# A change to a kernel

A Trainium2 kernel in Tile. Each change is traced through the code before it is run; then its result is given, and at the end why.

## The inputs

From the reference program:

~~~python
D_MODEL = 2048
BATCH = 1
SEQ = 512
DEPTH = 2
GRID_W = 64
CTX_LEN = 256
D_MIX = D_MODEL
MLA_V = 128
MLA_NOPE = 128
MLA_ROPE = 64
MLA_W = D_MIX // 2
MLA_HEADS = MLA_W // MLA_V
MLA_Q_RANK = 512
MLA_KV_RANK = 256
MLA_SCALE = (MLA_NOPE + MLA_ROPE) ** -0.5
MLA_QB = 128
LRU_W = D_MIX // 4
LRU_BLOCKS = 8
LRU_BW = LRU_W // LRU_BLOCKS
LRU_CONV = 4
LRU_C = 8.0
RET_HEADS = 4
RET_DH = 128
RET_W = RET_HEADS * RET_DH
RET_CHUNK = 128
RET_K_SCALE = RET_DH ** -0.5
ROPE_BASE = 10000.0
LN_EPS = 1e-5
RMS_EPS = 1e-6
ALPHA = (2 * DEPTH) ** 0.25
BETA = (8 * DEPTH) ** -0.25
SPLITS = (MLA_Q_RANK, MLA_KV_RANK, MLA_ROPE, MLA_W,
          LRU_W, LRU_W,
          RET_W, RET_W, RET_W, RET_W)
MIX_IN = sum(SPLITS)
kernel_name = 'hybrid_mla_rglru_retention_dit'
_drawn_inputs = setup_inputs
def setup_inputs(seed: int = 0) -> dict:
    key = jax.random.key(seed)
    ks = jax.random.split(key, 22)
    f32 = jnp.float32
    nrm = lambda k, shape, s: jax.random.normal(k, shape, f32) * s
    L = DEPTH
    u = jax.random.uniform(ks[17], (L, 2, LRU_W), f32, 0.9, 0.999)
    a0 = u ** (1.0 / LRU_C)
    lru_lambda = jnp.log(a0) - jnp.log1p(-a0)
    gamma0 = 1.0 - 2.0 ** (-5.0 - jnp.arange(RET_HEADS, dtype=f32))
    ret_decay = jnp.log(gamma0) - jnp.log1p(-gamma0) + nrm(ks[18], (L, 2, RET_HEADS), 0.05)
    return {
        'x': nrm(ks[0], (BATCH, SEQ, D_MODEL), 1.0),
        'c': nrm(ks[1], (BATCH, D_MODEL), 1.0),
        'ctx': nrm(ks[2], (BATCH, CTX_LEN, D_MODEL), 1.0),
        'c_ctx': nrm(ks[3], (D_MODEL,), 1.0),
        'w_ada': nrm(ks[4], (L, D_MODEL, 3 * D_MODEL), 0.5 * D_MODEL ** -0.5),
        'b_ada': nrm(ks[5], (L, 3 * D_MODEL), 0.02),
        'w_in': nrm(ks[6], (L, D_MODEL, MIX_IN), D_MODEL ** -0.5),
        'mla_q_norm_g': 1.0 + nrm(ks[7], (L, MLA_Q_RANK), 0.02),
        'mla_kv_norm_g': 1.0 + nrm(ks[8], (L, MLA_KV_RANK), 0.02),
        'mla_w_uq': nrm(ks[9], (L, MLA_Q_RANK, MLA_HEADS * (MLA_NOPE + MLA_ROPE)), MLA_Q_RANK ** -0.5),
        'mla_w_ukv': nrm(ks[10], (L, MLA_KV_RANK, MLA_HEADS * (MLA_NOPE + MLA_V)), MLA_KV_RANK ** -0.5),
        'lru_conv_w': nrm(ks[11], (L, LRU_CONV, LRU_W), LRU_CONV ** -0.5),
        'lru_conv_b': nrm(ks[12], (L, LRU_W), 0.02),
        'lru_w_r': nrm(ks[13], (L, 2, LRU_BLOCKS, LRU_BW, LRU_BW), LRU_BW ** -0.5),
        'lru_b_r': nrm(ks[14], (L, 2, LRU_W), 0.02),
        'lru_w_i': nrm(ks[15], (L, 2, LRU_BLOCKS, LRU_BW, LRU_BW), LRU_BW ** -0.5),
        'lru_b_i': nrm(ks[16], (L, 2, LRU_W), 0.02),
        'lru_lambda': lru_lambda,
        'ret_decay': ret_decay,
        'w_out': nrm(ks[19], (L, D_MIX, D_MODEL), BETA * D_MIX ** -0.5),
        'ln_g': 1.0 + nrm(ks[20], (L, D_MODEL), 0.02),
        'ln_b': nrm(ks[21], (L, D_MODEL), 0.02),
    }
def setup_inputs(seed=0):
    import zlib
    import numpy as np
    out = dict(_drawn_inputs(seed))
    spreads = {}
    factors = {'ctx': 3.165,
     'b_ada': 3.589,
     'mla_q_norm_g': 8.0,
     'mla_kv_norm_g': 8.0,
     'mla_w_uq': 8.0,
     'mla_w_ukv': 3.19,
     'lru_conv_b': 5.293,
     'lru_w_r': 3.268,
     'lru_b_r': 21.718,
     'lru_b_i': 8.0,
     'ret_decay': 21.992}
    for name, (base, spread) in spreads.items():
        noise = np.random.default_rng([zlib.crc32(name.encode()), seed]).standard_normal(out[name].shape)
        drawn = base * np.exp(spread * noise) if base else spread * noise
        out[name] = __import__('jax').numpy.asarray(drawn.astype(out[name].dtype))
    for name, factor in factors.items():
        out[name] = (out[name] * factor).astype(out[name].dtype)
    return out
~~~

## The kernel

This version passes the check below. Parts that the changes do not touch are left out, as marked.

~~~python
import math
from contextlib import ExitStack
import numpy as np
import concourse.bacc as bacc
import concourse.bass as bass
import concourse.tile as tile
from concourse import bass_utils, mybir
from concourse._compat import with_exitstack
F32 = mybir.dt.float32
F32R = mybir.dt.float32r
AF = mybir.ActivationFunctionType
OP = mybir.AluOpType
AX = mybir.AxisListType
P = 128
D = 2048
NK = D // P
DEPTH = 2
T_LAT = 512
T_CTX = 256
GRID_W = 64
ALPHA = (2 * DEPTH) ** 0.25
LN_EPS = 1e-5
RMS_EPS = 1e-6
MLA_SCALE = (128 + 64) ** -0.5
RET_SCALE = 128 ** -0.5
ROPE_BASE = 10000.0
TX = 1408
LATE = 8
EARLY = (5, 6)
SPLIT = 5
POOL = (1, 3, 4, 6, 7)
SLACK = [1.9, 0.3, -0.3, -0.5, 2.5]
RING = (16, 16, 16, 14, 12, 12, 8, 8)
KEEP = {"l": 10, "c": 4}
RANK = (2, 1, 0, 3)
ROOM = 1.8
NT = {"l": T_LAT, "c": T_CTX}
OFF = {"l": 0, "c": 512}
YORD = [8, 9, 10, 11, 12, 13, 14, 15, 0, 1, 2, 3, 4, 5, 6, 7]
PAR = {}
_n = 0
# ... lines 42 to 45 left out
NPAR = _n
RET_PERM = np.array([(m // 32) * 64 + b * 32 + m % 32
# ... lines 48 to 63 left out
def mcols(kind, j):
    c = COL0[kind]
    if kind in ("ret_q", "ret_k"):
        return c + j * P + RET_PERM
    return c + j * P + np.arange(P)
@with_exitstack
def hybrid_kernel(ctx: ExitStack, tc: tile.TileContext, a, out_l):
    nc = tc.nc
    ep = ctx.enter_context
    cst = ep(tc.tile_pool(name="cst", bufs=1))
    wst = ep(tc.tile_pool(name="wst", bufs=3))
    whl = ep(tc.tile_pool(name="whl", bufs=5))
    adp = ep(tc.tile_pool(name="adp", bufs=3))
    bigp = ep(tc.tile_pool(name="bigp", bufs=2))
    lp = ep(tc.tile_pool(name="lp", bufs=48))
    cp = ep(tc.tile_pool(name="cp", bufs=50))
    smp = ep(tc.tile_pool(name="smp", bufs=2))
    psA = ep(tc.tile_pool(name="psA", bufs=2, space=bass.MemoryType.PSUM))
    psB = ep(tc.tile_pool(name="psB", bufs=4, space=bass.MemoryType.PSUM))
    dr = ep(tc.tile_pool(name="dr", bufs=1, space=bass.MemoryType.DRAM))
    names = iter(range(10 ** 9))
    def nm(s):
        return f"{s}_{next(names)}"
    def LT(dt=F32):
        return lp.tile([P, 512], dt, name=nm("L"), tag="L")
    def CT(dt=F32):
        return cp.tile([P, 256], dt, name=nm("C"), tag="C")
    def ST(s, dt=F32):
        return LT(dt) if s == "l" else CT(dt)
    def BIG():
        return bigp.tile([P, 1552], F32, name=nm("big"), tag="big")
    def SM(w, tag, bufs=2):
        return smp.tile([P, w], F32, name=nm(tag), tag=tag, bufs=bufs)
# ... lines 97 to 100 left out
    def key(v):
        n = v.tensor.name
        return (n, v.offset) if n in halved else n
    def elems(v):
        return int(np.prod(v.shape[1:]))
    class Engine:
        def __init__(self, ns, fixed, per):
            self.ns, self.fixed, self.per, self.free, self.func = ns, fixed, per, 0.0, None
        def note(self, o, ins, func=None):
            ks = [key(v) for v in ins]
            t = max([clk[0], self.free, touch.get(key(o), 0.0)] + [ready.get(k, 0.0) for k in ks])
            t += self.fixed + self.per * max([elems(o)] + [elems(v) for v in ins])
            if func not in (None, AF.Copy, AF.Identity, AF.Square):
                func = AF.Exp if func == AF.Tanh else func
                t += 0.0 if func == self.func else 1.3
                self.func = func
            self.free = t
            ready[key(o)] = touch[key(o)] = t + 0.15
            for k in ks:
                touch[k] = max(touch.get(k, 0.0), t)
        def __getattr__(self, name):
            f = getattr(self.ns, name)
            def call(o, *a, **k):
                self.note(o, [v for v in (*a, *k.values()) if hasattr(v, "tensor")],
                          a[1] if name == "activation" else None)
                return f(o, *a, **k)
            return call
    V = Engine(nc.vector, 0.07, 0.00104)
    S = Engine(nc.scalar, 0.1, 0.00085)
    G = Engine(nc.gpsimd, 0.15, 0.0021)
    dma_free = [0.0]
    def fetch(o, i):
        nc.sync.dma_start(o, i)
        dma_free[0] = max(dma_free[0], clk[0]) + elems(o) * 512 / 360e3
        ready[key(o)] = dma_free[0] + 2.2
    act = S.activation
    tt = V.tensor_tensor
    ts = V.tensor_scalar
    stt = V.scalar_tensor_tensor
    def copyA(o, i):
        act(o, i, AF.Copy)
    def psum(pool, w, tag):
        t = pool.tile([P, w], F32, name=nm("p" + tag.lower()), tag=tag)
        touch[key(t)] = touch.get(ring[tag].pop(0), 0.0)
        ring[tag].append(key(t))
        return t
    def PA():
        return psum(psA, 1024, "A")
    def PB():
        return psum(psB, 512, "B")
    def pe_note(o, ins, dur):
        t = max([clk[0], 0.0 if key(o) in ready else touch.get(key(o), 0.0)]
                + [ready.get(key(v), 0.0) for v in ins])
        clk[0] = t + dur
        ready[key(o)] = clk[0] + 0.2
        for v in ins:
            touch[key(v)] = max(touch.get(key(v), 0.0), clk[0])
    def mm(o, w, r, **kw):
        n = r.shape[-1]
        full = r.dtype == F32
        pe_note(o, (w, r), max(n, 32) * (4 if full else 1) / 2400 / (4 if full and w.shape[-1] <= 32 else 1))
        nc.tensor.matmul(o, w, r, **kw)
    def transpose(o, i, k=P):
        pe_note(o, (i,), 0.11)
        nc.tensor.transpose(o, i, ident[0:k, 0:k])
    def pair(s):
        return ST(s, F32R), ST(s, F32R)
    def split(hi, lo, src):
        copyA(hi, src)
        tt(lo, src, hi.bitcast(F32), op=OP.subtract)
    def split_task(srcs):
        r = {s: pair(s) for s in srcs}
        for s in srcs:
            copyA(r[s][0], srcs[s])
        yield [r[s][0] for s in srcs]
        for s in srcs:
            tt(r[s][1], srcs[s], r[s][0].bitcast(F32), op=OP.subtract)
        return r
    class Weights:
        def __init__(self, srcs, packed):
            self.srcs, self.packed, self.n, self.st, self.hl = srcs, packed, 0, {}, {}
        def load(self, i):
            if i < len(self.srcs) and i not in self.st:
                st = wst.tile([P, 1024], F32, name=nm("ws"), tag="ws")
                fetch(st, self.srcs[i])
                self.st[i] = st
        def high(self, i):
            if i < 2 * len(self.srcs) and i not in self.hl:
                self.load(i // 2)
                hi = whl.tile([P, 512], F32R, name=nm("wh"), tag="wh")
                lo = whl.tile([P, 512], F32R, name=nm("wl"), tag="wl", bufs=4)
                o = (i % 2) * 512
                src = self.st[i // 2][:, o:o + 512]
                if i // 2 in self.packed:
                    src = src.rearrange("p (n k c) -> p n k c", n=2, c=64)
                    copyA(self.part(hi, 0), src[:, 0])
                else:
                    copyA(hi, src)
                self.hl[i] = [hi, lo, src]
        def low(self, i):
            if i in self.hl and self.hl[i][2] is not None:
                hi, lo, src = self.hl[i]
                if i // 2 in self.packed:
                    copyA(self.part(lo, 0), src[:, 1])
                    for n, t in enumerate((hi, lo)):
                        tt(self.part(t, 1), src[:, n], self.part(t, 0).bitcast(F32), op=OP.subtract)
                else:
                    tt(lo, src, hi.bitcast(F32), op=OP.subtract)
                self.hl[i][2] = None
        def part(self, t, n):
            return t.rearrange("p (k n c) -> p k n c", n=2, c=64)[:, :, n]
        def prepare(self, i):
            for k in range(5):
                self.high(i + k)
                if k < 4:
                    self.low(i + k)
        def get(self):
            i = self.n
            self.n += 1
            self.prepare(i)
            self.load((i + 5) // 2)
            self.load((i + 7) // 2)
            return self.hl.pop(i)[:2]
    bg, later, lanes = [], [], []
    done = set()
    banks = [4]
    def take(n):
        while banks[0] < n:
            yield 0.3
        banks[0] -= n
    def give(n):
        banks[0] += n
    def spawn(g, alone=False, behind=None):
        bg.append([g, clk[0], alone, behind])
    def defer(d, f):
        later.append((clk[0] + d, f))
    def when(d):
        if d is None:
            return clk[0]
        if isinstance(d, (int, float)):
            return clk[0] + d
        if isinstance(d, (list, tuple)):
            return max(when(v) for v in d)
        return ready.get(key(d), 0.0)
    def resume(lst, t):
        try:
            t[1] = when(next(t[0]))
        except StopIteration:
            lst.remove(t)
    agenda = []
    busy = [False]
    def step():
        while later and later[0][0] <= clk[0]:
            later.pop(0)[1]()
        if agenda:
            agenda[0].go(False)
            if agenda[0].done():
                agenda.pop()
        for t in list(bg[:1 if any(t[2] for t in bg[:2]) else 2]):
            for _ in range(4):
# ... lines 261 to 265 left out
    def flush():
        while later:
            later.pop(0)[1]()
    def drain():
        while bg:
            clk[0] += 0.5
            step()
    def mm3(pss, wa, wb, xs, first, last, pause=None):
        for ps, (xh, xl) in zip(pss, xs):
            mm(ps, wa, xh, start=first, stop=False)
            mm(ps, wa, xl, start=False, stop=False)
        if pause:
            pause()
        for ps, (xh, xl) in zip(pss, xs):
            mm(ps, wb, xh, start=False, stop=last)
    ident = cst.tile([P, P], F32, name="ident")
    fetch(ident, a["ident"])
    cvec = cst.tile([P, NK, 2], F32, name="cvec")
    fetch(cvec, a["cc"])
    par = cst.tile([P, DEPTH, NPAR], F32, name="par")
    fetch(par, a["par"])
    ones = cst.tile([P, P], F32, name="ones")
    V.memset(ones, 1.0 / P)
    one32 = cst.tile([P, 32], F32, name="one32")
    V.memset(one32, 1.0)
    cond = LT().rearrange("p (k c) -> p k c", c=32)
    V.memset(cond, 0.0)
    cond2 = cst.tile([P, NK, 2], F32, name="cond2")
    act(cond2, cvec, AF.Silu)
    V.tensor_copy(cond[:, :, 0:2], cond2)
    lns = cst.tile([P, 1], F32, name="lns")
    V.memset(lns, math.log(RET_SCALE))
    tiny = cst.tile([P, 1], F32, name="tiny")
    V.memset(tiny, 1e-35)
    ada = [cst.tile([P, 48, 2], F32, name=f"ada{l}") for l in range(DEPTH)]
    GB = [cst.tile([P, 2, 2, NK], F32, name=f"gb{l}") for l in range(DEPTH)]
    spt = cst.tile([P, 16 * DEPTH], F32, name="spt")
    def pv(l, k, i, n=1):
        o = PAR[k][0] + i
        return par[:, l, o:o + n]
    class Ada:
        def __init__(self, order):
            self.todo = [(cbs, n, q) for cbs in order for n in range(len(cbs)) for q in range(8)]
            self.w, self.n, self.nl = {}, 0, 0
        def load(self, i, slot):
            while self.nl < min(i, len(self.todo)):
                cbs, n, q = self.todo[self.nl]
                w = slot()
                fetch(w, a["wada"][cbs[n], :, q * 512:(q + 1) * 512])
                self.w[self.nl] = w
                self.nl += 1
        def steps(self, slot, ahead):
            cbs = self.todo[self.n][0]
            bank = PB()
            ps, pt = bank[:, 0:256], bank[:, 256:512]
            for n in range(len(cbs)):
                for q in range(0, 8, 2):
                    self.load(self.n + ahead, slot)
                    for g in range(4):
                        w = self.w[self.n + g // 2]
                        mm(ps[32 * g:32 * g + 32, n * 256:n * 256 + 256], cond[:, 2 * q + g, :],
                           w[:, (g % 2) * 256:(g % 2) * 256 + 256], start=(q == 0), stop=(q == 6),
                           tile_position=(0, 32 * g))
                    for _ in range(2):
                        self.w.pop(self.n)
                        self.n += 1
                    self.load(self.n + ahead, slot)
                    yield 0
            ev = LT()[:, 0:256]
            copyA(ev, ps)
            yield 3
            for k in range(2 * len(cbs)):
                transpose(pt[:, k * P:(k + 1) * P], ev[:, k * P:(k + 1) * P])
            yield 0
            for n, cb in enumerate(cbs):
                v = pt[:, n * 256:n * 256 + 256].rearrange("p (k g r) -> p k r g", k=2, g=4)[:, :, 0:2, :]
                o = ada[0][:, 2 * cb:2 * cb + 2, :]
                V.tensor_reduce(o, v, axis=AX.X, op=OP.add)
                tt(o, o, pv(0, "b_ada", 2 * cb, 2).unsqueeze(2).to_broadcast([P, 2, 2]), op=OP.add)
    def ada_rest(blocks):
        todo = [(i, k) for i in range(len(blocks)) for k in range(NK)]
        w = {}
        def load(n):
            if n < len(todo):
                i, k = todo[n]
                w[n] = adp.tile([P, 512], F32, name=nm("aw"), tag="aw")
                fetch(w[n], a["wadb"][i, k])
        for n in range(3):
            load(n)
        yield w[0]
        for i, (l, b) in enumerate(blocks):
            cs = 1 if l == DEPTH - 1 and b >= 8 else 2
            acc = [adp.tile([P, 512], F32, name=nm("acc"), tag=f"acc{c}", bufs=1) for c in range(cs)]
            for k in range(NK):
# ... lines 360 to 367 left out
                del w[n]
                load(n + 3)
                if n + 1 in w:
                    yield w[n + 1]
# ... lines 372 to 380 left out
            n = 64 * cs
            copyA(acc[0][0:n, 0:256], ps[0:n, 0:256])
            give(1)
            yield acc[0]
# ... lines 385 to 401 left out
    def g_block(j, n):
        ts(GB[0][:, :, 0, j:j + n], ada[0][:, 16 + j:16 + j + n, :].rearrange("p k i -> p i k"), 1.0, None, op0=OP.add)
    def b_block(j, n):
        V.tensor_copy(GB[0][:, :, 1, j:j + n], ada[0][:, j:j + n, :].rearrange("p k i -> p i k"))
    def gb_block(l, j, n):
        for i in range(2):
            G = GB[l][:, i, 0, j:j + n]
            B = GB[l][:, i, 1, j:j + n]
            sc = ada[l][:, 16 + j:16 + j + n, i]
            sh = ada[l][:, j:j + n, i]
            ts(G, sc, 1.0, None, op0=OP.add)
            tt(B, G, pv(l - 1, "ln_b", j, n), op=OP.mult)
            tt(B, B, sh, op=OP.add)
            tt(G, G, pv(l - 1, "ln_g", j, n), op=OP.mult)
    def gt_block(l, cs):
        ts(ada[l][:, 32:48, 0:cs], ada[l][:, 32:48, 0:cs], 1.0 / ALPHA, None, op0=OP.mult)
        done.add(("gt", l))
# ... lines 419 to 424 left out
        tt(e3, v, q3, op=OP.min)
# ... lines 426 to 429 left out
        tt(s, s, e, op=OP.mult)
        tt(r, s, s, op=OP.mult)
# ... lines 432 to 437 left out
        tt(acc, acc, s, op=OP.mult)
        ts(q, q, 0.0, None, op0=OP.max)
        tt(spt, q, acc, op=OP.add)
    def rsq(v, w):
        r, t = SM(w, "rsq_r"), SM(w, "rsq_t")
        act(t, v, AF.Sqrt)
        yield t
        V.reciprocal(r, t)
        tt(t, r, r, op=OP.mult)
        tt(t, t, v, op=OP.mult)
        ts(t, t, -0.5, 1.5, op0=OP.mult, op1=OP.add)
        tt(r, r, t, op=OP.mult)
        return r
    def fold(src, T):
        n = T // P
        ps = PB()
        for t in range(n):
            transpose(ps[:, t * P:(t + 1) * P], src[:, t * P:(t + 1) * P])
        o = SM(n, "fold")
        V.tensor_reduce(o, ps[:, :T].rearrange("p (t f) -> p t f", f=P), axis=AX.X, op=OP.add)
        return o
    def spread(col, n):
        ps = PB()
        for t in range(n):
            transpose(ps[:, t * P:(t + 1) * P], col[:, t:t + 1].to_broadcast([P, P]))
        return ps
    class Stat:
        def __init__(self, T, parts):
            self.T = T
            self.s, self.sd, self.qd, self.sq = (v[:, 0:T] for v in parts)
            self.r, self.m = self.s, self.sq
        def part(self, c):
            return Stat(c.stop - c.start, [v[:, c] for v in (self.s, self.sd, self.qd, self.sq)])
        def add(self, j, z):
            T = self.T
# ... lines 473 to 507 left out
        def norm(self, z, pool=True):
            tt(z, z, self.r, op=OP.mult)
            (G if pool else V).tensor_tensor(z, z, self.m, op=OP.subtract)
    def dram(name, n, w, dt=F32):
        return [dr.tile([P, w], dt, name=f"{name}{i}", tag=f"{name}{i}") for i in range(n)]
# ... lines 513 to 515 left out
    def store(o, i, d=2.0):
        defer(max(ready.get(key(i), 0.0) - clk[0], 0.0) + 0.2, lambda: nc.sync.dma_start(o, i))
    def spill_y(i, s, yh, yl):
        store(yd[s, "h"][i], yh.bitcast(F32))
        store(yd[s, "l"][i], yl.bitcast(F32))
    x = {}
    def xget(s, k):
        while (s, k) not in x:
            clk[0] += 0.5
            step()
        return x[s, k]
    def x_high(l, s, j, z):
        i = 0 if s == "l" else 1
        xm, (xh, xl) = ST(s), pair(s)
        ts(xm, z, GB[l][:, i, 0, j:j + 1], GB[l][:, i, 1, j:j + 1], op0=OP.mult, op1=OP.add)
        copyA(xh, xm)
        return xm, xh, xl
    def x_low(s, j, xm, xh, xl):
        tt(xl, xm, xh.bitcast(F32), op=OP.subtract)
        x[s, j] = (xh, xl)
    OUT = [[(m, "lc" if m >= LATE else "l") for m in range(NK)] + [(m, "c") for m in range(LATE)],
           [(m, "l") for m in (*range(NK), *range(NK - SPLIT, NK))]]
    wsrc, packed = [], set()
    for l in range(DEPTH):
        wsrc += [a["wing"][l, j] for j in range(8)]
        tiles = iter(range(len(mtiles(l))))
        for kind, _ in mtiles(l):
# ... lines 543 to 550 left out
    W = Weights(wsrc, packed)
    def project(xs, segs):
        ps = PA()
        o = {s: ps[:, OFF[s]:OFF[s] + NT[s]] for s in segs}
        for b in range(4):
            wh, wl = W.get()
            for kk in range(4):
                k = 4 * b + kk
                c = slice(kk * P, (kk + 1) * P)
                mm3([o[s] for s in segs], wh[:, c], wl[:, c], [xs(s, k) for s in segs], k == 0, k == NK - 1, step)
                step()
        return o
# ... lines 563 to 576 left out
    def unpack(pss, s):
        z, b = ST(s), ST(s)
        copyA(b[0:64], pss[s][64:128])
        for h in (slice(0, 64), slice(64, 128)):
            tt(z[h], pss[s][0:64], b[0:64], op=OP.add)
        return z
    SHUF = [(i + 16) % 32 for i in range(32)]
    def rope(raw, cs):
        yield raw
        sw, sh = LT(), LT()
        V.stream_shuffle(sh, raw, SHUF)
        G.tensor_tensor(sw, raw, cs[0], op=OP.mult)
        tt(sh, sh, cs[1], op=OP.mult)
        yield sw, sh
        tt(raw, sw, sh, op=OP.add)
        yield raw
    def rope_tables(k):
        t = [cst.tile([P, 512], F32, name=nm("cs"), tag=f"cs{i}") for i in range(2)]
        for i in range(2):
            fetch(t[i], a["rope"][k, i])
        return t
    def psplit(src, s):
        hl = pair(s)
        split(hl[0], hl[1], src)
        return hl
    PAD = {"l": 0, "c": 516}
    def lru_pad(pss, b, scale=None):
        G.memset(b[:, 0:2], 0.0)
        G.memset(b[:, 514:518], 0.0)
        G.memset(b[:, 774:776], 0.0)
        for s in "lc":
            o = b[:, PAD[s] + 2:PAD[s] + 2 + NT[s]]
            if scale:
                tt(o, pss[s], scale[s], op=OP.mult)
            else:
                copyA(o, pss[s])
    def lru(l, j, pad, gate, segs):
        st = LT()
# ... lines 615 to 630 left out
        HALF = [slice(0, 64), slice(64, 128)]
# ... lines 632 to 708 left out
    def silu_tiles(pss):
        r = {}
        for s, ps in pss.items():
            r[s] = ST(s)
            act(r[s], ps, AF.Silu)
        return r
    def raw_tiles(pss):
        r = {}
        for s, ps in pss.items():
            r[s] = ST(s)
            copyA(r[s], ps)
        return r
# ... lines 721 to 734 left out
    def ret_qk_evac(pss):
        r = {}
        for s, ps in pss.items():
            if s == "l":
                r[s] = LT()
                copyA(r[s], ps)
            else:
                r[s] = psplit(ps, s)
        return r
    def ret_rope(t, cs):
        yield from rope(t["l"], cs)
        t.update((yield from split_task({"l": t["l"]})))
        yield t["l"][1]
        t["ok"] = True
    def ret_vt(raw, v):
        for s, z in list(raw.items()):
            yield z
            yield from take(1)
            pt = PB()
            for t in range(NT[s] // P):
                transpose(pt[:, t * P:(t + 1) * P], z[:, t * P:(t + 1) * P])
            yield pt
            v.update((yield from split_task({s: pt[:, :NT[s]]})))
            give(1)
        yield v["l"][1], v["c"][1]
        v["ok"] = True
    tbusy = [False]
    def ret_head(l, h, q, k, v, gate, segs):
# ... lines 763 to 765 left out
        T = yield from ret_decay(l, h)
# ... lines 767 to 780 left out
            def pv_out(last):
                i, p, v = pend.pop(0)
                for a, b in ((0, 0), (0, 1), (1, 0)):
                    mm(po[:, :n], v[a], p[b], start=(i == 0 and a + b == 0), stop=(last and a == 1))
# ... lines 785 to 873 left out
    def kr_task(t, cs, kr):
        yield from rope(t["l"], cs)
        kr.update((yield from split_task({"l": t["l"]})))
        kr["c"] = t["c"]
    def small_proj(w, off, xs, segs, pause):
        ps = PA()
        n = len(xs)
        wh, wl = w
        for k in range(n):
            c = slice(off + k * P, off + (k + 1) * P)
            mm3([ps[:, OFF[s]:OFF[s] + NT[s]] for s in segs], wh[:, c], wl[:, c],
                [xs[k][s] for s in segs], k == 0, k == n - 1)
            pause()
        return {s: ps[:, OFF[s]:OFF[s] + NT[s]] for s in segs}
    KEYS = [("l", 0), ("l", 1), ("l", 2), ("l", 3), ("c", 0), ("c", 1)]
    class Attention:
        def __init__(self, l, qn, kvn, kr, cs, qsegs, yl):
            self.qn, self.kvn, self.kr, self.cs, self.qsegs = qn, kvn, kr, cs, qsegs
            self.prj = [{} for _ in range(4)]
            self.units = []
            for pr in range(4):
                for i in range(2):
                    for s in qsegs:
                        share = {}
                        self.units += [Unit(self, pr, i, s, hf, share, yl if pr == 3 else None)
                                       for hf in range(NT[s] // 256)]
            self.steps = [(pr, n) for pr in range(4) for n in range(8)]
            self.iS, self.iT, self.iV = (0, 0), (0, 0), 0
            self.a = 2
            self.posts, self.count = [], iter(range(10 ** 9))
        def after(self, t, g, urgent=False):
            self.posts.append((not urgent, t, next(self.count), g))
# ... lines 906 to 941 left out
        def split_out(self, o, n, pss):
            r = yield from split_task(pss)
            self.a += 1
            o[n] = r
        def split_values(self, o, k, ps):
            r = yield from split_task({"l": ps})
            give(1)
            o[k] = r["l"]
# ... lines 950 to 986 left out
        def scores(self):
            n, qi = self.iS
            self.a -= 1
            self.units[n].scores(qi)
            self.iS = (n, 1) if qi == 0 else (n + 1, 0)
        def turn(self):
            n, kp = self.iT
            banks[0] -= 1
            self.units[n].turn(kp)
            self.iT = (n, kp + 1) if kp + 1 < self.units[n].parts() else (n + 1, 0)
        def values(self):
            banks[0] -= 1
            self.units[self.iV].values()
            self.iV += 1
        def fill(self):
            self.project(*self.steps.pop(0))
        def go(self, wait):
            self.poll()
            o = self.options()
            if o:
                t = min((max(t, clk[0]), k, i) for i, (t, k, _) in enumerate(o))
                if t[0] <= clk[0]:
                    o[t[2]][2]()
                    return True
            if wait:
                ts_ = [v[0] for v in o] + [p[1] for p in self.posts]
                clk[0] = max(min(ts_) if ts_ else 0.0, clk[0] + 0.05)
            return False
        def done(self):
            return self.iV == len(self.units) and not self.posts
    class Unit:
        def __init__(self, at, pr, i, s, hf, share, keep):
            self.at, self.o, self.h, self.s, self.hf, self.i = at, at.prj[pr], 2 * pr + i, s, hf, i
            self.keys = KEYS if s == "l" else KEYS[4:]
            self.ksegs = "lc" if s == "l" else "c"
            self.off = {"l": 0, "c": 512 if s == "l" else 0}
            self.share, self.keep = share, keep
            self.normal, self.pt = [], {}
        def prepared(self):
            ks = [self.i, 3 + self.i, ("r", self.i)]
            if any(k not in self.o for k in ks):
                return None
            kn, q, qr = (self.o[k] for k in ks)
            return max(when([v for s in self.ksegs for v in kn[s]]), when(q[self.s]), when(qr[self.s]))
# ... lines 1031 to 1047 left out
        def softmax(self, ps, qi):
            nkey = len(self.keys) * P
            sc = ps[:, :nkey]
            sm = smp.tile([P, 4], F32, name=nm("soft"), tag="soft", bufs=4)
# ... lines 1052 to 1061 left out
        def turn(self, kp):
            pt = PB()
            for kk in range(2):
                for qi in range(2):
                    src = qi * 768 + (2 * kp + kk) * P
                    transpose(pt[:, kk * 256 + qi * P:kk * 256 + (qi + 1) * P], self.P[:, src:src + P])
            self.at.after(ready[key(pt)], self.turned(kp, pt))
        def turned(self, kp, pt):
            r = yield from split_task({"l": pt})
            give(1)
            self.pt[kp] = r["l"]
        def parts(self):
            return len(self.keys) // 2
        def complete(self):
            vs = [(ks, kt // 2) for ks, kt in self.keys[::2]]
            if len(self.pt) < self.parts() or any(v not in self.o for v in vs):
                return None
            return max(when(list(self.pt[kp])) for kp in self.pt) or 1e-9
# ... lines 1080 to 1110 left out
    def y_load(s, i, y):
        yh, yl = pair(s)
        fetch(yh.bitcast(F32), yd[s, "h"][i])
        fetch(yl.bitcast(F32), yd[s, "l"][i])
        y[i] = (yh, yl)
    def yget(y, i):
        while i not in y:
            clk[0] += 0.5
            step()
        return y[i]
    def out_proj(l, y, stats):
        zs = {s: [] for s in stats}
        held = []
        def xs(s, k):
            if k == 2 and held:
                stats[held[0][0]].add(0, held.pop(0)[1])
            return yget(y[s], YORD[k])
# ... lines 1128 to 1148 left out
        for m, segs in OUT[l]:
# ... lines 1150 to 1155 left out
            for s in segs:
                i = 0 if s == "l" else 1
                stt(z[s], ps[s], ada[l][:, 32 + m, i:i + 1], z[s], op0=OP.mult, op1=OP.add)
                zs[s].append((m, z[s]))
                if len(zs[s]) == 1:
                    held.append((s, z[s]))
                else:
                    stats[s].add(len(zs[s]) - 1, z[s])
                if len(zs[s]) == NK:
                    spawn(norm_task(l, s, [z for _, z in sorted(zs[s], key=lambda t: t[0])], stats[s]), s == "l")
    def norm_task(l, s, zs, stat, c=slice(0, T_LAT)):
        yield from stat.finish(LN_EPS / ALPHA ** 2)
# ... lines 1168 to 1171 left out
        for m in range(NK + 2):
# ... lines 1173 to 1175 left out
            if 0 < m <= NK:
                z = zs[m - 1]
                yield z
                if not last:
                    h[m - 1] = x_high(l + 1, s, m - 1, z)
                if last or s == "l":
                    o = z if last else ST(s)
                    act(o, z, AF.Identity, bias=pv(l, "ln_b", m - 1), scale=pv(l, "ln_g", m - 1))
                    store(out_l[m - 1][:, c] if last else res[s][m - 1], o, 0 if last else 2)
            if m > 1 and not last:
                yield h[m - 2][1]
                x_low(s, m - 2, *h.pop(m - 2))
                yield
    ep(tc.manual_schedule())
    AD = Ada([(b,) for b in (8, 9, 10, 11, 0, 12, 1, 13, 2, 14, 3, 15, 4, 5, 6, 7)])
    z0 = {"l": [], "c": []}
    def tokens(j2):
        for j in (2 * j2, 2 * j2 + 1):
            for s, src in (("l", a["xT"]), ("c", a["cT"])):
                z = ST(s)
                fetch(z, src[j])
                z0[s].append(z)
    tokens(0)
    AD.load(8, LT)
    W.load(0)
    tokens(1)
    AD.load(12, LT)
    tokens(2)
    tokens(3)
    AD.load(16, LT)
    W.load(1)
    shift = {}
    for s in "lc":
        shift[s] = ST(s)
        ps = PB()
        mm(ps[:, :NT[s]], ones, z0[s][0], start=True, stop=True)
        copyA(shift[s], ps[:, :NT[s]])
    sums = PB()
    squares = {s: [ST(s) for _ in range(2)] for s in "lc"}
    def center(j2):
        for j in (2 * j2, 2 * j2 + 1):
            for s in "lc":
                z = z0[s][j]
                tt(z, z, shift[s], op=OP.subtract)
                act(squares[s][j % 2], z, AF.Square)
    def add_up(j2):
        for j in (2 * j2, 2 * j2 + 1):
            for i, s in enumerate("lc"):
                for n, v in enumerate((z0[s][j], squares[s][j % 2])):
                    g = 64 * i + 32 * n
                    mm(sums[g:g + 32, :NT[s]], one32, v, start=j == 0, stop=j == NK - 1, tile_position=(0, g),
                       skip_group_check=True)
    rstd, rmean = {}, {}
    def statistics():
        sd = LT()
        V.memset(sd[64:128, 256:512], 0.0)
        copyA(sd[0:64], sums[0:64])
        copyA(sd[64:128, 0:256], sums[64:128, 0:256])
        yield
        ps = PB()
        for t in range(4):
            transpose(ps[:, t * P:(t + 1) * P], sd[:, t * P:(t + 1) * P])
        tot = SM(16, "tot", 1).rearrange("p (t q) -> p t q", q=4)
        V.tensor_reduce(tot, ps.rearrange("p (t q r) -> p t q r", q=4, r=32), axis=AX.X, op=OP.add)
        mu, v, t = SM(6, "st_mu6", 1), SM(6, "st_v6", 1), SM(6, "st_t6", 1)
        for i, c in enumerate((slice(0, 4), slice(4, 6))):
            n = c.stop - c.start
            ts(mu[:, c], tot[:, 0:n, 2 * i], 1.0 / (D * 32), None, op0=OP.mult)
            ts(v[:, c], tot[:, 0:n, 2 * i + 1], 1.0 / (D * 32), LN_EPS, op0=OP.mult, op1=OP.add)
        tt(t, mu, mu, op=OP.mult)
        tt(v, v, t, op=OP.subtract)
        yield
        r = yield from rsq(v, 6)
        tt(mu, mu, r, op=OP.mult)
        yield
        for dst, col in ((rstd, r), (rmean, mu)):
            dst["l"] = LT()
            bc = spread(col[:, 0:4], 4)
            yield
            copyA(dst["l"], bc)
            yield
        bc = PB()
        for t in range(4):
            transpose(bc[:, t * P:(t + 1) * P], (r, mu)[t // 2][:, 4 + t % 2:5 + t % 2].to_broadcast([P, P]))
        yield
        for n, dst in enumerate((rstd, rmean)):
            dst["c"] = CT()
            copyA(dst["c"], bc[:, 256 * n:256 * n + 256])
        yield
    def group_psum():
        pl_, pc_ = [PA(), PA()], [PB(), PB()]
        return [{"l": pl_[j // 2][:, (j % 2) * 512:(j % 2) * 512 + 512],
                 "c": pc_[j // 2][:, (j % 2) * 256:(j % 2) * 256 + 256]} for j in range(4)]
    xt = {}
    def scaled(j2):
        g_block(2 * j2, 2)
        ks = [(s, k) for k in (2 * j2, 2 * j2 + 1) for s in "lc"]
        for s, k in ks:
            xt[s, k] = pair(s)
            act(xt[s, k][0], z0[s][k], AF.Identity, scale=GB[0][:, "lc".index(s), 0, k:k + 1])
        for s, k in ks:
            stt(xt[s, k][1], z0[s][k], GB[0][:, "lc".index(s), 0, k:k + 1], xt[s, k][0].bitcast(F32),
                op0=OP.mult, op1=OP.subtract)
    def whole(j2):
        b_block(2 * j2, 2)
        ks = [(s, k) for k in (2 * j2, 2 * j2 + 1) for s in "lc"]
        for s, k in ks:
            z = z0[s][k]
            tt(z, z, rstd[s], op=OP.mult)
            G.tensor_tensor(z, z, rmean[s], op=OP.subtract)
        h = [x_high(0, s, k, z0[s][k]) for s, k in ks]
        for (s, k), v in zip(ks, h):
            x_low(s, k, *v)
            if k < KEEP[s]:
                store(res[s][k], z0[s][k], 0)
    def group(xps, j2, segs, xs=xget, pause=lambda: None):
        for k in (2 * j2, 2 * j2 + 1):
            wh, wl = W.get()
            for j in range(4):
                c = slice(j * P, (j + 1) * P)
                v = {s: xs(s, k) for s in segs}
                for s in segs:
                    st_ = k == 0 and (s == "l" or j % 2 == 0)
                    mm(xps[j][s], wh[:, c], v[s][0], start=st_, stop=False, skip_group_check=True)
                    mm(xps[j][s], wh[:, c], v[s][1], start=False, stop=False, skip_group_check=True)
                for s in segs:
                    mm(xps[j][s], wl[:, c], v[s][0], start=False, stop=k == NK - 1, skip_group_check=True)
                pause()
                step()
    def chain(*gs):
        for g in gs:
            yield from g
    def calls(*fs):
        for f in fs:
            f()
            yield
    W.prepare(0)
    center(0)
    for _ in AD.steps(LT, 16):
        pass
    scaled(0)
    add_up(0)
    for j2 in range(4, 8):
        tokens(j2)
        AD.load(16 + j2 - 3, LT)
    center(1)
    xps = group_psum()
    for i in range(8):
        st = [AD.steps(LT, RING[i]) for _ in range(1 if i == 7 else 2)]
        if i == 0:
            work = chain(calls(lambda: add_up(1), lambda: center(2)), st[0], calls(lambda: scaled(1)),
                         calls(lambda: add_up(2), lambda: center(3)), st[1], calls(lambda: add_up(3)))
        elif i == 1:
            work = chain(calls(lambda: center(4), lambda: add_up(4), lambda: center(5)), st[0],
                         calls(lambda: add_up(5), lambda: center(6), lambda: add_up(6), lambda: center(7)), st[1],
                         calls(lambda: add_up(7)), statistics())
        else:
            work = chain(*st)
        if 0 < i < 7:
            scaled(i + 1)
        for j in {7: (5, 6)}.get(i, (i - 2,) if i > 1 else ()):
            whole(j)
        group(xps, i, "lc", lambda s, k: xt[s, k], lambda: next(work, None))
        for _ in work:
            pass
    def fix_pads(pads):
        cols = LT()
        cv = cols.rearrange("p (k c) -> p k c", c=32)
        V.memset(cols, 0.0)
        for n in range(2):
            V.tensor_copy(cv[:, :, 2 * n:2 * n + 2], GB[0][:, :, n, :].rearrange("p i k -> p k i"))
        w = {}
        def load(k):
            w[k] = LT()
            fetch(w[k], a["wing"][0, k // 2, :, k % 2 * 512:k % 2 * 512 + 512])
        for k in range(4):
            load(k)
        yield cols
        yield from take(1)
        ps = PB()
        for q in range(4):
            yield [w[4 * q + g] for g in range(4)]
            for g in range(4):
                k = 4 * q + g
                mm(ps[32 * g:32 * g + 32, :], cv[:, k, :], w.pop(k), start=q == 0, stop=q == 3, tile_position=(0, 32 * g))
            if q < 3:
                for g in range(4):
                    load(4 * q + 4 + g)
        yield ps
        ev = LT()
        copyA(ev, ps)
        yield ev
        pt = PB()
        for j in range(4):
            transpose(pt[:, j * P:(j + 1) * P], ev[:, j * P:(j + 1) * P])
        give(1)
        yield pt
        o = SM(16, "fix", 1).rearrange("p (j r) -> p j r", j=4)
        V.tensor_reduce(o, pt.rearrange("p (j g r) -> p j r g", j=4, g=4)[:, :, 0:4, :], axis=AX.X, op=OP.add)
        ts(o[:, :, 0:2], o[:, :, 0:2], -1.0, None, op0=OP.mult)
        yield o
        for j in range(4):
            for i, s in enumerate("lc"):
                z = pads[j][:, PAD[s] + 2:PAD[s] + 2 + NT[s]]
                stt(z, rmean[s], o[:, j, i:i + 1], z, op0=OP.mult, op1=OP.add)
                act(z, z, AF.Identity, bias=o[:, j, 2 + i:3 + i])
            yield pads[j]
    whole(7)
    pads0 = []
    for j in range(4):
        if j % 2 == 0:
            b = BIG()
        pads0.append(b[:, 776 * (j % 2):776 * (j % 2) + 776])
        lru_pad(xps[j], pads0[j], rstd)
    for k in range(NK):
        for s in "lc":
            if k >= KEEP[s]:
                store(res[s][k], z0[s][k], 0)
    spawn(fix_pads(pads0), True)
    spawn(softplus_neg(), True)
    lanes.append([ada_rest([(0, 8 + b) for b in range(4)] + [(1, b) for b in range(12)]), 0.0])
    for l in range(DEPTH):
        last = l == DEPTH - 1
        qsegs = "l" if last else "lc"
        def proj(segs):
            return project(xget, segs)
# ... lines 1402 to 1405 left out
        for j in range(4):
            gates.append({})
            if l == 0:
                spawn(lru(l, j, pads[j], gates[j], qsegs), True)
# ... lines 1410 to 1412 left out
        else:
            pa = [PA(), PA()]
            gps = [{"l": pa[j // 2][:, (j % 2) * 512:(j % 2) * 512 + 512]} for j in range(4)]
            for j2 in range(8):
                group(gps, j2, "l")
            for j in range(4):
                gates[j].update(silu_tiles(gps[j]))
            for j in range(4):
                if j % 2 == 0:
                    b = BIG()
                pads.append(b[:, 776 * (j % 2):776 * (j % 2) + 776])
                lru_pad(proj("lc"), pads[-1])
                spawn(lru(l, j, pads[j], gates[j], qsegs), True)
        def mla_gates(js):
            for j in js:
                g = silu_tiles(proj(qsegs))
                for s in qsegs:
                    store(gd[s][j], g[s])
# ... lines 1431 to 1438 left out
            spawn(ret_vt(raw_tiles(proj("lc")), v))
# ... lines 1440 to 1442 left out
        kv = [raw_tiles(proj("lc")) for _ in range(2)]
# ... lines 1444 to 1456 left out
        def reload():
            for i in YORD[:3]:
                y_load("l", i, y["l"])
                yield 1
        at = Attention(l, qn, kvn, kr, cs2, qsegs, y["l"])
# ... lines 1462 to 1475 left out
        def rest():
            while agenda:
                yield 0.3
            flush()
            if not last:
                for i in YORD:
                    y_load("c", i, y["c"])
                    yield 1
# ... lines 1484 to 1494 left out
def rope_table(dim):
    rows = T_LAT // GRID_W
    quarter = dim // 4
    inv = (np.float32(ROPE_BASE) ** (-np.arange(quarter, dtype=np.float32) / np.float32(quarter))).astype(np.float32)
    row = np.repeat(np.arange(rows, dtype=np.float32), GRID_W)
    col = np.tile(np.arange(GRID_W, dtype=np.float32), rows)
    ang = np.stack([row[:, None] * inv, col[:, None] * inv], axis=1)
    c, s = np.cos(ang), np.sin(ang)
    full_c = np.concatenate([c, c], axis=2).reshape(T_LAT, 2, 2, quarter)
    full_s = np.concatenate([-s, s], axis=2).reshape(T_LAT, 2, 2, quarter)
    return [np.ascontiguousarray(v.reshape(T_LAT, dim).T.astype(np.float32)) for v in (full_c, full_s)]
def host_arrays(x, c, ctx, c_ctx, w_ada, b_ada, w_in, mla_q_norm_g, mla_kv_norm_g, mla_w_uq, mla_w_ukv,
                lru_conv_w, lru_conv_b, lru_w_r, lru_b_r, lru_w_i, lru_b_i, lru_lambda, ret_decay,
                w_out, ln_g, ln_b):
    L = DEPTH
    cont = np.ascontiguousarray
    def vec(v):
        v = np.asarray(v)
        return v.reshape(L, -1, P).transpose(2, 0, 1)
    A = {}
# ... lines 1515 to 1555 left out
def build(arrays):
    nc = bacc.Bacc("TRN2", target_bir_lowering=False, num_devices=1)
    a = {k: nc.dram_tensor(k, v.shape, mybir.dt.from_np(v.dtype), kind="ExternalInput").ap() for k, v in arrays.items()}
    o = nc.dram_tensor("out", (NK, P, T_LAT), F32, kind="ExternalOutput").ap()
    with tile.TileContext(nc) as tc:
        hybrid_kernel(tc, a, o)
    nc.finalize()
    return nc
def kernel(**inputs):
    arrays = host_arrays(**inputs)
    nc = build(arrays)
    res = bass_utils.run_bass_kernel_spmd(nc, [arrays], core_ids=[0])
    o = np.asarray(res.results[0]["out"])
    return np.ascontiguousarray(o.reshape(D, T_LAT).T)[None]
~~~

## The check

Each version is built for the chip and then run in the instruction-level simulator with its race detector on. The run must end, and the outputs must be finite and agree with the reference within bounds. A version can fail by a data race, a semaphore race, a deadlock, NaN or inf, wrong values, a read of memory that it has not written, or a refusal by the build. The simulator fills memory that was never written with NaN and refuses most reads of bytes that still belong to an earlier tile. Tile gives a tile its slot at its first write; tiles of one tag take their slots in the order in which the code first writes them, while other ready work may be reordered; a deadlock over slots is found when the kernel is built. The race detector takes semaphore waits and drains, with what follows from them, as order. Queue order serves between TensorE's matmuls and transposes, except in the row-tile case below; on another engine it does not order a compute instruction's write after an earlier compute instruction's read, whatever the distance. It also counts as data races, when nothing orders them, two engines on one PSUM bank and 32-partition quadrant, reads included; two matmuls from different row tiles of one tiling mode into one bank and quadrant; and two Pool instructions in which different Q7 cores both read or both write the same 16 partitions, the cores being counted from each operand's start partition. A wait on an engine's compute instruction covers its earlier compute instructions. Most reads of SBUF or PSUM bytes last written under another tensor's name are refused, padding included.

## Change 1, to the kernel above

~~~diff
--- before.py
+++ after.py
@@ -32,6 +32,7 @@
 SLACK = [1.9, 0.3, -0.3, -0.5, 2.5]
 RING = (16, 16, 16, 14, 12, 12, 8, 8)
 KEEP = {"l": 10, "c": 4}
+WHOLE = {3: (0,), 4: (1,), 5: (2, 3), 6: (4,), 7: (5, 6)}
 RANK = (2, 1, 0, 3)
 ROOM = 1.8
 NT = {"l": T_LAT, "c": T_CTX}
@@ -178,7 +179,7 @@
         return r
     class Weights:
         def __init__(self, srcs, packed):
-            self.srcs, self.packed, self.n, self.st, self.hl = srcs, packed, 0, {}, {}
+            self.srcs, self.packed, self.n, self.st, self.hl, self.depth = srcs, packed, 0, {}, {}, 5
         def load(self, i):
             if i < len(self.srcs) and i not in self.st:
                 st = wst.tile([P, 1024], F32, name=nm("ws"), tag="ws")
@@ -210,7 +211,7 @@
         def part(self, t, n):
             return t.rearrange("p (k n c) -> p k n c", n=2, c=64)[:, :, n]
         def prepare(self, i):
-            for k in range(5):
+            for k in range(self.depth):
                 self.high(i + k)
                 if k < 4:
                     self.low(i + k)
@@ -218,8 +219,8 @@
             i = self.n
             self.n += 1
             self.prepare(i)
-            self.load((i + 5) // 2)
-            self.load((i + 7) // 2)
+            self.load((i + self.depth) // 2)
+            self.load((i + self.depth + 2) // 2)
             return self.hl.pop(i)[:2]
     bg, later, lanes = [], [], []
     done = set()
@@ -307,8 +308,10 @@
         def __init__(self, order):
             self.todo = [(cbs, n, q) for cbs in order for n in range(len(cbs)) for q in range(8)]
             self.w, self.n, self.nl = {}, 0, 0
+            self.before, self.then = {}, {}
         def load(self, i, slot):
             while self.nl < min(i, len(self.todo)):
+                self.before.pop(self.nl, int)()
                 cbs, n, q = self.todo[self.nl]
                 w = slot()
                 fetch(w, a["wada"][cbs[n], :, q * 512:(q + 1) * 512])
@@ -320,6 +323,7 @@
             ps, pt = bank[:, 0:256], bank[:, 256:512]
             for n in range(len(cbs)):
                 for q in range(0, 8, 2):
+                    self.then.pop(self.n, int)()
                     self.load(self.n + ahead, slot)
                     for g in range(4):
                         w = self.w[self.n + g // 2]
@@ -1195,15 +1199,15 @@
                 z = ST(s)
                 fetch(z, src[j])
                 z0[s].append(z)
+    for j in range(1, 8):
+        AD.before[4 * j + 4] = lambda j=j: tokens(j)
+        AD.then[4 * j + 4] = lambda j=j: (center(j), add_up(j - 1))
+    AD.then[36] = lambda: add_up(7)
     tokens(0)
     AD.load(8, LT)
     W.load(0)
-    tokens(1)
-    AD.load(12, LT)
-    tokens(2)
-    tokens(3)
+    W.depth = 2
     AD.load(16, LT)
-    W.load(1)
     shift = {}
     for s in "lc":
         shift[s] = ST(s)
@@ -1309,31 +1313,26 @@
         for f in fs:
             f()
             yield
-    W.prepare(0)
     center(0)
+    for n in range(2):
+        W.high(n)
+        W.low(n)
     for _ in AD.steps(LT, 16):
         pass
     scaled(0)
-    add_up(0)
-    for j2 in range(4, 8):
-        tokens(j2)
-        AD.load(16 + j2 - 3, LT)
-    center(1)
     xps = group_psum()
     for i in range(8):
+        W.depth = 2 if i < 6 else 5
         st = [AD.steps(LT, RING[i]) for _ in range(1 if i == 7 else 2)]
         if i == 0:
-            work = chain(calls(lambda: add_up(1), lambda: center(2)), st[0], calls(lambda: scaled(1)),
-                         calls(lambda: add_up(2), lambda: center(3)), st[1], calls(lambda: add_up(3)))
-        elif i == 1:
-            work = chain(calls(lambda: center(4), lambda: add_up(4), lambda: center(5)), st[0],
-                         calls(lambda: add_up(5), lambda: center(6), lambda: add_up(6), lambda: center(7)), st[1],
-                         calls(lambda: add_up(7)), statistics())
+            work = chain(st[0], calls(lambda: scaled(1)), st[1])
+        elif i == 2:
+            work = chain(statistics(), *st)
         else:
             work = chain(*st)
         if 0 < i < 7:
             scaled(i + 1)
-        for j in {7: (5, 6)}.get(i, (i - 2,) if i > 1 else ()):
+        for j in WHOLE.get(i, ()):
             whole(j)
         group(xps, i, "lc", lambda s, k: xt[s, k], lambda: next(work, None))
         for _ in work:
~~~

### Trace

1. The hunks, in order.
   - `WHOLE` sets which `whole(j)` calls precede each group.
   - `Weights.depth` replaces the constant 5 in `prepare` and `get` (tags ws, wh, wl).
   - `Ada.before` and `Ada.then` are hooks keyed by load index and by step index.
   - The part in the kernel body fills the hooks. `tokens(j)` goes at load 4j+4, `(center(j), add_up(j - 1))` at step 4j+4, and `add_up(7)` at step 36.
   - The explicit `tokens`, `center`, `add_up` and `W.prepare(0)` calls go. Two weight halves are prepared by `high`/`low`.
   - `statistics()` moves from the end of group 1 to the start of group 2. Tags touched include L, C and B (pool psB).

2. Hook timing for tokens. `AD.load(8, LT)` makes loads 0..7, so key 8 does not fire. `AD.load(16, LT)` fires `tokens(1)` at 8 and `tokens(2)` at 12. In the first `AD.steps(LT, 16)`, n goes 0 to 8 and the loads reach 24. Keys 16 and 20 therefore fire `tokens(3)` and `tokens(4)`. The lookahead is 16 throughout groups 0 to 2, so `tokens(j)` always precedes step 4j+4. The default argument `j=j` binds each index, and `pop(..., int)()` is harmless where there is no hook. Every z0 tile is fetched before `center` reads it.

3. Hook timing for steps. The first `AD.steps` has n = 0, 2, 4, 6 and fires nothing. Group 0 covers n = 8..22 and fires keys 8, 12, 16, 20. Group 1 covers n = 24..38 and fires 24, 28, 32 and 36. All eight centers and all eight sums are thus issued before group 2, where `statistics()` runs. The sums bank gets j=0 with `start` and j=15 with `stop`, in order.

4. Is z0 centered before `scaled` reads it? `scaled(1)` follows `st[0]` of group 0, and step 8 in it ran `center(1)`. `scaled(2)` opens group 1, and `center(2)` ran at step 12. `scaled(3)` opens group 2, and `center(3)` ran at step 16. That part holds.

5. Are the squares still those of the summed tokens? The buffers are `squares = {s: [ST(s) for _ in range(2)] for s in "lc"}`, two per stream and indexed by `j % 2`. `center(0)` writes token 0's square to buffer 0 and token 1's to buffer 1.
   - The old code then called `add_up(0)` before `center(1)`, and later always `add_up(j)` before `center(j+1)`.
   - The new tuple `(center(j), add_up(j - 1))` evaluates left to right.
   - Step 8: `center(1)` runs `act(squares[s][j % 2], z, AF.Square)` for channel tiles 2 and 3, overwriting both buffers. `add_up(0)` then issues matmuls for j=0 and 1 reading `squares[s][0]` and `squares[s][1]`, which now hold tiles 2 and 3.
   - Step 20, a middle trip: `center(4)` writes squares 8 and 9, and `add_up(3)` for tiles 6 and 7 reads those.
   - Step 32: `center(7)` writes 14 and 15, and `add_up(6)` reads them.
   - Step 36: `add_up(7)` reads 14 and 15 again.

6. The effect. The plain sums read `z0[s][j]`, one tile per channel block, so the mean stays right. The sum of squares omits tiles 0 and 1 and counts tiles 14 and 15 twice. That is 256 of 2048 channels replaced by another 256, for every token of both streams. For normal data the difference of two 256-term sums of squares has a spread near sqrt(4·256) = 32 out of 2048. The variance is off by about 1.6 percent and rstd by about 0.8 percent, differently for each token.
   In addition the squares are taken after `tt(z, z, shift[s])`, where shift is the mean of tile 0. It is common to all channels, so it adds little to the difference.

7. Does a dependency turn this into a race? Tile orders accesses by program order: `center(1)`'s write comes after `center(0)`'s write, and `add_up(0)`'s read after `center(1)`'s. Every pair is ordered, so it is a clean read of the wrong contents. The variance stays positive (a sum of squares near D or more minus a small squared mean), so `Sqrt` and `reciprocal` stay finite.

8. Where the error goes. `rstd` scales z0 in `whole` and the lru pads through `lru_pad(xps[j], pads0[j], rstd)`. z0 becomes both the residual and the layer-0 input. The final layer norm removes a common per-token scale only in part, since the added B and the attention mixing across tokens are not scaled with it. The MLA norms and `mla_w_uq` are multiplied by 8, which makes scores sensitive. Matmuls use high/low float32r splits, so accuracy well below one percent is the design aim; the bound itself is not printed.

9. PSUM banks. psB has 4 slots. In group 0 the first writes are pc0, then sums at step 8, then the Ada bank, with pc1 following at j=2: four live. `statistics()` in group 2 copies sums out before its own `PB()` is written, and no Ada bank is live beside it because `chain` is sequential. That fits.

10. Weights at depth 2. `get` at i=0 finds halves 0 and 1 already prepared from ws 0, then loads 1 and 2: three ws slots. At group 6 depth becomes 5: halves 12..16 come from ws 6, 7 and 8, with wh at five and wl at four, and ws 9 takes the slot of ws 6. No read precedes its load.

11. Modulation columns. `whole(0)` in group 3 needs block 0 (group 1), `whole(3)` in group 5 needs block 3 (group 4), and `whole(5)`, `whole(6)` in group 7 need blocks 5 and 6 (group 6). All are present, and rstd exists from group 2.

12. L slots (48). Before the whole calls of group 5: cond 1, z 12, Ada weights 12, x 8, xt 8, rstd and rmean 2, giving 43. `whole(2)` leaves 47, since its two z stores are deferred, and `whole(3)` wants up to 51 in strict code order, and one more while an `xl` is written beside its `xm`. The same count for the old group 7 (8+6+20+4+3 = 41, then 45, then 49) also exceeds 48. There, later ready work such as matmuls releasing xt and Ada weights has to go first. In group 5 the deferred stores, the Ada matmuls on weights already loaded and the xt readers can likewise release slots. A deadlock remains possible but is not shown.

13. Weighing. The swapped order of `center(j)` and `add_up(j - 1)` over two square buffers is certain on every schedule and gives finite, wrong variances. The slot pressure in group 5 is only possible. The forecast is that the kernel builds, runs, and disagrees with the reference by more than the bounds.

Verdict before the run: it gives wrong values (chance of passing: 4 in 100).

### Result

The version deadlocked.

~~~text
DeadlockException: Deadlock detected!
Tile L_327_1557 (needed by I-1558, InstDMACopy from kernel.py::134) is waiting for a slot of tag 'L' of pool 'lp' (bufs=48); all of that tag's slots are held by L_0_97, L_104_569, L_106_573, L_171_922, L_173_941, L_207_1068, L_208_1069, L_213_1078, L_214_1079, L_22_267, L_245_1234, L_246_1235, L_24_271, L_250_1254, L_251_1255, L_256_1264, L_257_1265, L_279_1395, L_280_1397, L_281_1403, L_282_1405, L_284_1414, L_285_1415, L_288_1420, L_289_1421, L_293_1440, L_294_1441, L_299_1450, L_300_1451, L_305_1473, L_306_1474, L_311_1483, L_312_1484, L_320_1513, L_321_1515, L_322_1527, L_323_1529, L_324_1 [cut]
If the tiles on a line above must be live at the same time, raise bufs= for their tag or give some of them another tag.
  line 1565, in kernel: nc = build(arrays)
  line 1559, in build: with tile.TileContext(nc) as tc:
~~~

## Trying a fix

All 48 slots of `L` are held when Ada load 107, `L_327`, needs one in group 5. Names recounted; the list is cut. Held: `cond`, `rstd`, `rmean`, twelve z0, sixteen x, six xt, Ada weights 96..106. That is 3+12+16+6+11 = 48; `ev` follows as the fiftieth. TensorE reaches the transposes of `ev` after two of tile 11's four trips, so `L_245` and `L_246` cannot be freed. `WHOLE` set it off: `5: (2, 3)` keeps `L_22` and `L_24` unstored, where the old order ran `whole(2)` in group 4. A repair must free those two; block 2 exists after group 3, so group 4 can take `whole(2)` again, without shrinking `RING`. Step 5's swapped squares are a second fault: with two square buffers, each sum must precede the next `center`.

~~~diff
--- before.py
+++ after.py
@@ -33,5 +33,5 @@
 RING = (16, 16, 16, 14, 12, 12, 8, 8)
 KEEP = {"l": 10, "c": 4}
-WHOLE = {3: (0,), 4: (1,), 5: (2, 3), 6: (4,), 7: (5, 6)}
+WHOLE = {3: (0,), 4: (1, 2), 5: (3,), 6: (4,), 7: (5, 6)}
 RANK = (2, 1, 0, 3)
 ROOM = 1.8
@@ -1202,5 +1202,5 @@
     for j in range(1, 8):
         AD.before[4 * j + 4] = lambda j=j: tokens(j)
-        AD.then[4 * j + 4] = lambda j=j: (center(j), add_up(j - 1))
+        AD.then[4 * j + 4] = lambda j=j: (add_up(j - 1), center(j))
     AD.then[36] = lambda: add_up(7)
     tokens(0)
~~~

At `ev` in group 5 the count becomes 3+10+16+6+12+1 = 48, and in group 4, with no store issued since its start, 3+14+12+6+12+1 = 48. Both fit without a spare slot. `whole(2)` in group 4 briefly asks for 52, but tile 8's matmuls and eight Ada weights can free ten first. Swapping the hook restores the variance. The risk is a later deadlock or race, since the modelled clock also steers left-out parts; a pass is more likely. Chance of passing: 77 in 100.

The patched version passed the check.

The run confirms that the build now finds slots for every L tile and that outputs agree; the patched version was not run on a chip. No run tested either hunk alone, so the need for the swap rests on reading. The patch cures both faults. It gives up `whole(2)` one group later and lets `center(j)` wait for the sums before it. "A repair must free those two" is too strong: a smaller `RING[5]` also frees slots.

## Why change 1 failed

The rule that decides the case is Tile's: tiles of one tag are first written in code order, so an L tile that finds no slot also blocks every L tile behind it, and, under this kernel's `tc.manual_schedule()`, each engine queue that waits for one of those. Before the change, `whole(2)` ran a group sooner, which left its deferred stores time to be issued.

The second rule concerns the square buffers. Tile orders a read after the last earlier write in the code, so each sum has to be written before the next `center` refills its buffers. The old calls kept that order.

On a chip. The build stops while the instructions are being ordered, so no program exists and nothing reaches a chip.

The trace in hindsight. Step 12 had the right place and levels: 43, then 47, then "wants up to 51 in strict code order", briefly 52. It closed with "can likewise release slots", assumed by analogy with group 7 and not followed. From 51, xt tile 10 gives back two and the twelfth weight is not yet placed, which is exactly 48. In the old group 7 all Ada weights are already loaded, and after the `whole` calls the eight live ones can be consumed before the next L tile, `ev`, is needed. In group 5 `self.load(self.n + ahead, slot)` asks for more before that. The deferred stores depend on the build-time clock, and step 12 counted on them without placing them in the code order.

Step 13 then ranked the value fault as the forecast, though a build deadlock is met first.

Steps 5 to 7 found a real second fault by reading. Its effect was never run alone: the first version stopped in the build, and the patched version mends both faults at once.

To carry over. When a change groups allocations of one tag closer together while deferred stores still hold older tiles, count the live slots at the next prefetch in that tag. Then name the instruction that frees one and check that it does not stand behind a later tile of the same tag.
